# A change to a kernel

A Trainium2 kernel in Tile. Each change is traced through the code before it is run; then its result is given, and at the end why.

## The inputs

From the reference program:

~~~python
D_MODEL = 1024
BATCH = 1
SEQ = 128
DEPTH = 2
DEC_BATCH = 1
DEC_SEQ = 512
PAST_LEN = 128
N_GROUPS = 4
GROUP_W = D_MODEL // N_GROUPS
HEAD_DIM = 64
CONV_CH = GROUP_W
CONV_WIDTH = 3
SGU_W = GROUP_W
SGU_HEADS = SGU_W // HEAD_DIM
CHUNK = 128
MLA_HEADS = 4
MLA_NOPE = 64
MLA_ROPE = 32
MLA_V = GROUP_W // MLA_HEADS
MLA_Q_LORA = D_MODEL // 4
MLA_KV_LORA = D_MODEL // 8
SWA_HEADS = GROUP_W // HEAD_DIM
SWA_KV_HEADS = 2
SWA_GROUP = SWA_HEADS // SWA_KV_HEADS
SWA_WINDOW = 128
SWA_BLOCK = 128
Q_BLOCK = 128
MLP_HIDDEN = 4 * D_MODEL
GRID_W = 64
ROPE_THETA = 10000.0
EPS = 1e-6
N_MOD = 6
IN_COLS = 3 * CONV_CH + 2 * SGU_W + MLA_Q_LORA + MLA_KV_LORA + MLA_ROPE + (SWA_HEADS + 2 * SWA_KV_HEADS) * HEAD_DIM
MLA_SCALE = (MLA_NOPE + MLA_ROPE) ** -0.5
SWA_SCALE = HEAD_DIM ** -0.5
NEG_INF = -1e30
kernel_name = 'hybrid_flow_prefix_step'
~~~

The reference program's inputs, by name, type and shape:

~~~text
x_prompt: float32 [1, 128, 1024]
x_sample: float32 [1, 512, 1024]
cache_mla_ckv: float32 [1, 2, 128, 128]
cache_mla_kpe: float32 [1, 2, 128, 32]
cache_swa_k: float32 [1, 2, 128, 2, 64]
cache_swa_v: float32 [1, 2, 128, 2, 64]
c: float32 [1, 1024]
c_ctx: float32 [1024]
w_ada: float32 [2, 1024, 6144]
b_ada: float32 [2, 6144]
norm1: float32 [2, 1024]
norm2: float32 [2, 1024]
w_in: float32 [2, 1024, 2208]
conv_w: float32 [2, 3, 256]
sgu_norm: float32 [2, 256]
sgu_w: float32 [2, 4, 128, 128]
sgu_b: float32 [2, 4, 128]
mla_q_norm: float32 [2, 256]
mla_w_q_up: float32 [2, 256, 384]
mla_kv_norm: float32 [2, 128]
mla_w_kv_up: float32 [2, 128, 512]
swa_sink: float32 [2, 4]
w_out: float32 [2, 1024, 1024]
mlp_w1: float32 [2, 1024, 4096]
mlp_w2: float32 [2, 4096, 1024]
final_norm: float32 [1024]
~~~

## The kernel

This version passes the check below. Parts that the changes do not touch are left out, as marked.

~~~python
from contextlib import ExitStack
import numpy as np
import concourse.bass as bass
import concourse.tile as tile
from concourse import mybir
from concourse._compat import with_exitstack
from concourse.masks import make_identity
F32 = mybir.dt.float32
F32R = mybir.dt.float32r
BF16 = mybir.dt.bfloat16
AF = mybir.ActivationFunctionType
ALU = mybir.AluOpType
AX = mybir.AxisListType
PSUM = bass.MemoryType.PSUM
D = 1024
KT = 8
LAT = 512
CTX = 128
TOK = LAT + CTX
DEPTH = 2
HID = 4096
EPS = 1e-6
MLA_SCALE = 96 ** -0.5
SWA_SCALE = 0.125
GELU_C = 0.044715
K_FIRST = (0, 1, 2, 3, 6, 7, 4, 5)
K_PAIRS = (0, 4, 1, 5, 2, 6, 3, 7)
NB = 4
C1 = ((1, 1),)
C2 = ((1, 1, 0), (1, 0, 0))
GELU_S = float(np.sqrt(2.0 / np.pi))
HALVES = ((0, 384), (384, 256))
HT = TOK // 2
REGIONS = (((0, 384, 0),), ((384, 128, 0), (512, 128, 1)))
U_SQ, U_SK, U_AC, U_AX, U_AB = 0, 2, 3, 5, 7
U_W1 = 9
U_W2 = 41
N_UNITS = 73
V_BADA, V_N1, V_N2, V_QN, V_CW, V_SB, V_END = 0, 48, 56, 64, 66, 72, 76
R_KV, R_SG, R_SINK, R_END = 0, 128, 384, 388
@with_exitstack
def step_kernel(ctx, tc, xT, wf, wt, wt3, wo1, wo2, wq, wkvs, wada, wnat, wnat2, vec, rows, fnorm, cvec, cache, kpec,
                masks, rope_s, rope_q, rope_k, o_y, o_ckv, o_kpe, o_k, o_v):
    nc = tc.nc
    const = ctx.enter_context(tc.tile_pool(name="const", bufs=1))
    pool_a = ctx.enter_context(tc.tile_pool(name="pa", bufs=12))
    pool_b = ctx.enter_context(tc.tile_pool(name="pb", bufs=6))
    pool_p = ctx.enter_context(tc.tile_pool(name="pp", bufs=5))
    rawp = ctx.enter_context(tc.tile_pool(name="raw", bufs=3))
    hlp = ctx.enter_context(tc.tile_pool(name="hl", bufs=4))
    t2 = ctx.enter_context(tc.tile_pool(name="t2", bufs=3))
    sm = ctx.enter_context(tc.tile_pool(name="sm", bufs=2))
    mm = ctx.enter_context(tc.tile_pool(name="mm", bufs=2, space=PSUM))
    fl = ctx.enter_context(tc.tile_pool(name="fl", bufs=2, space=PSUM))
    s2 = ctx.enter_context(tc.tile_pool(name="s2", bufs=2, space=PSUM))
    phase = {}
    def open_phase(name, **pools):
        phase["stack"] = ExitStack()
        for key, bufs in pools.items():
            phase[key] = phase["stack"].enter_context(
                tc.tile_pool(name=f"{key}_{name}", bufs=bufs, reuse_waits="tile"))
    def close_phase():
        phase.pop("stack").close()
    uid = [0]
    def nm(s):
        uid[0] += 1
        return f"{s}_{uid[0]}"
    turn = [0]
    def bank(s="bk", which=None):
        if which is None:
            which = turn[0]
            turn[0] ^= 1
        return (mm, fl)[which].tile([128, 512], F32, tag=("mm", "fl")[which], name=nm(s))
    def bank2(s="bk2"):
        return s2.tile([128, 2, 512], F32, tag="s2", name=nm(s))
    def ta(shape, s, dt=F32R):
        return pool_a.tile(shape, dt, tag="a", name=nm(s))
    def tb(shape, s, dt=F32R):
        return pool_b.tile(shape, dt, tag="b", name=nm(s))
    def tp(shape, s):
        return pool_p.tile(shape, F32, tag="p", name=nm(s))
    def tt(shape, s, dt=F32R):
        return phase["pt"].tile(shape, dt, tag="t", name=nm(s))
    def pair():
        return [ta([128, 2, TOK], "y") for _ in range(2)]
    def tmp2(shape, s):
        return t2.tile(shape, F32, tag="t2", name=nm(s))
    def f(ap):
        return ap.bitcast(F32)
    x = const.tile([128, KT, TOK], F32, name="x")
    cb = const.tile([128, 2, D], F32, name="cb")
    cs = const.tile([128, 2, KT], F32, name="cs")
    nc.sync.dma_start(out=cs, in_=cvec)
    vecs = []
    for l in range(DEPTH):
        vecs.append(const.tile([128, V_END], F32, name=f"vec{l}"))
# ... lines 97 to 99 left out
    ident = const.tile([128, 128], F32, name="ident")
    make_identity(nc, ident)
    ones = const.tile([128, 1], F32, name="ones")
    nc.vector.memset(ones, 1.0)
    mhalf = const.tile([128, 8], F32, name="mhalf")
    nc.gpsimd.memset(mhalf, -0.5)
    fn = const.tile([128, KT], F32, name="fn")
    def late_consts():
        nc.sync.dma_start(out=vecs[1], in_=vec[1])
        nc.sync.dma_start(out=fn, in_=fnorm)
    ce = const.tile([128, 2, KT], F32, name="ce")
# ... lines 111 to 114 left out
    def broadcast_c():
        for g in range(2):
            for j in range(2):
                ps = bank("cb")
                for i in range(4):
                    k = 4 * j + i
                    nc.tensor.matmul(ps[:, 128 * i:128 * (i + 1)], lhsT=cs[:, g, k:k + 1].to_broadcast([128, 128]),
                                     rhs=ident, start=True, stop=True)
                nc.scalar.copy(cb[:, g, 512 * j:512 * (j + 1)], ps)
    modt = [const.tile([128, 2, 48], F32, name=f"mod{l}") for l in range(DEPTH)]
    mods = [[modt[l][:, g, :] for g in range(2)] for l in range(DEPTH)]
    gains = [[[const.tile([128, KT], F32, name=f"gain{l}{g}{n}") for n in range(2)] for g in range(2)]
             for l in range(DEPTH)]
    def ada_tile(l, ct, pool=None):
        raw = pool([128, D], "adaw", F32) if pool else rawp.tile([128, D], F32, tag="raw", name=nm("adaw"))
        nc.sync.dma_start(out=raw, in_=wada[l, ct])
        junk = bank2("junk").rearrange("p a b -> p (a b)")
        for g in range(2):
            nc.vector.tensor_tensor_reduce(
                out=raw if g else junk, in0=raw, in1=cb[:, g, :], op0=ALU.mult, op1=ALU.add, scale=1.0,
                scalar=vecs[l][:, V_BADA + ct:V_BADA + ct + 1], accum_out=mods[l][g][:, ct:ct + 1])
        v, k = divmod(ct, KT)
        if v in (1, 4):
            gain(l, v // 4, k, 1)
    def gain(l, n, k, w):
        base, c0 = (V_N1, V_N2)[n], (KT, 4 * KT)[n] + k
        for g in range(2):
            nc.vector.scalar_tensor_tensor(
                out=gains[l][g][n][:, k:k + w], in0=mods[l][g][:, c0:c0 + w], scalar=1.0,
                in1=vecs[l][:, base + k:base + k + w], op0=ALU.add, op1=ALU.mult)
    class AdaRows:
        def __init__(self, k0, nk):
            self.k0, self.nk = k0, nk
            self.ps = bank2("adar") if nk == 4 else bank("adar").rearrange("p (v n) -> p v n", v=2)
        def step(self, k, raw):
            w = 128 * self.nk
            for v in range(2):
                nc.tensor.matmul(self.ps[0:2, v, :], lhsT=cs[:, :, k], rhs=raw[:, w * v:w * v + w],
                                 start=(k == 0 and (v == 0 or self.nk == 4)),
                                 stop=(k == KT - 1 and (v == 1 or self.nk == 4)))
        def finish(self):
            k0, nk = self.k0, self.nk
            r = ta([128, 2, 128 * nk], "adas", F32)
            nc.scalar.copy(r[0:2], self.ps[0:2])
            pt = bank("adat")
# ... lines 160 to 165 left out
                nc.vector.tensor_tensor(
                    out=modt[0][:, :, c0:c0 + nk].rearrange("p g k -> p k g"),
                    in0=pt[:, 2 * nk * v:2 * nk * (v + 1)].rearrange("p (k g) -> p k g", g=2),
                    in1=vecs[0][:, V_BADA + c0:V_BADA + c0 + nk].unsqueeze(2).to_broadcast([128, nk, 2]), op=ALU.add)
            gain(0, 0, k0, nk)
    def ada_stream():
        for v in range(2, 6):
            for k in range(KT):
                yield 0, v * KT + k
        for v in (0, 1, 3, 4, 5, 2):
            for k in range(KT):
                yield 1, v * KT + k
    ada_it = ada_stream()
    def ada_steps(n, pool=None):
        for _ in range(n):
            t = next(ada_it, None)
            if t is not None:
                ada_tile(*t, pool)
    def load_unit(src, n=1024, pool=False):
        raw = rawp.tile([128, 1024], F32, tag="raw", name=nm("raw"))
        nc.sync.dma_start(out=raw[:, :n], in_=src)
        hl = hlp.tile([128, 2, 1024], F32R, tag="hl", name=nm("hl"))
        nc.scalar.copy(hl[:, 0, :n], raw[:, :n])
        (nc.gpsimd if pool else nc.vector).tensor_sub(hl[:, 1, :n], raw[:, :n], f(hl[:, 0, :n]))
        return hl
    def transpose(out, src):
        nc.tensor.transpose(out, src, ident)
    def mm3(out, lhs, rhs, start, stop, more=False):
        nc.tensor.matmul(out, lhsT=lhs[0], rhs=rhs[0], start=start, stop=False, skip_group_check=more)
        nc.tensor.matmul(out, lhsT=lhs[0], rhs=rhs[1], start=False, stop=False, skip_group_check=more)
        nc.tensor.matmul(out, lhsT=lhs[1], rhs=rhs[0], start=False, stop=stop, skip_group_check=more)
    def split(h_out, l_out, src):
        nc.scalar.copy(h_out, src)
        nc.vector.tensor_sub(l_out, src, f(h_out))
    class Norm:
        def __init__(self):
            self.rb = None
            self.s = tp([128, TOK], "ss")
        def add(self, k, t0, n, pool=False):
            if k == 0:
                nc.scalar.activation(self.s[:, t0:t0 + n], x[:, k, t0:t0 + n], AF.Square)
                return
            sq = tmp2([128, 384], "sq")
            nc.scalar.activation(sq[:, :n], x[:, k, t0:t0 + n], AF.Square)
            (nc.gpsimd if pool else nc.vector).tensor_add(self.s[:, t0:t0 + n], self.s[:, t0:t0 + n], sq[:, :n])
        def start(self):
            for k in range(KT):
                for t0, n in HALVES:
                    self.add(k, t0, n)
            self.rb = tp([128, TOK], "rbs")
            for half in range(2):
                rb = self.rstd(half)
                t0, n = HALVES[half]
                nc.scalar.copy(self.rb[:, t0:t0 + n], rb[:, :n])
        def rstd(self, half):
            t0, n = HALVES[half]
            nt = n // 128
            two = bank2("rb")
            rb, ps = two[:, 0, :], two[:, 1, :]
            for i in range(nt):
                nc.tensor.matmul(ps[:, i:i + 1], lhsT=self.s[:, t0 + 128 * i:t0 + 128 * (i + 1)],
                                 rhs=ones, start=True, stop=True)
            st = sm.tile([128, 2, 4], F32, tag="nst", name=nm("nst"))
# ... lines 229 to 236 left out
    def first_modulate():
# ... lines 238 to 242 left out
        for k in range(KT):
            raw = (tb if k % 2 == 0 or k >= 6 else tt)([128, D], "adan", F32)
            nc.sync.dma_start(out=raw, in_=wnat[k])
            ar.step(k, raw)
        ts = [None] * KT
        for i in range(3):
            two = ta([128, 2, TOK], "xr", F32)
            ts[2 * i], ts[2 * i + 1] = two[:, 0, :], two[:, 1, :]
        ts[6], ts[7] = tp([128, TOK], "xr"), tp([128, TOK], "xr")
        for k in range(KT):
            nc.vector.tensor_mul(ts[k], x[:, k, :], norm.rb)
        ar.finish()
        for k in (6, 7):
            ada_tile(0, k, tb)
            ada_tile(0, KT + k, tb)
        ar = AdaRows(4, 2)
        for k in range(0, KT, 2):
            raw = tb([128, 2, 512], "adan", F32)
            nc.sync.dma_start(out=raw, in_=wnat2[:, k:k + 2, :])
            for i in range(2):
# ... lines 263 to 271 left out
        late_consts()
        return h
    class Modulate:
        def __init__(self, norm, l, which):
            self.norm, self.l, self.which, self.sh = norm, l, which, (0, 24)[which]
            self.h, self.rb = [None] * KT, [None] * 2
            self.hf = None
        def step(self, half, k):
            if half == 0:
                self.h[k] = ta([128, 2, TOK], "h")
            if k == 0:
                self.rb[half] = self.norm.rstd(half)
            b0 = HALVES[half][0]
            t = tmp2([128, 384], "mt")
            for t0, n, g in REGIONS[half]:
                o = t0 - b0
                nc.vector.scalar_tensor_tensor(
                    out=t[:, o:o + n], in0=x[:, k, t0:t0 + n], scalar=gains[self.l][g][self.which][:, k:k + 1],
                    in1=self.rb[half][:, o:o + n], op0=ALU.mult, op1=ALU.mult)
            for t0, n, g in REGIONS[half]:
                o = t0 - b0
                shift = mods[self.l][g][:, self.sh + k:self.sh + k + 1]
                hh = self.h[k][:, 0, t0:t0 + n]
                nc.scalar.activation(hh, t[:, o:o + n], AF.Identity, bias=shift)
                if self.hf is not None and self.hf[k % 4] is not None:
                    nc.scalar.activation(self.hf[k % 4][:, k // 4, t0:t0 + n], t[:, o:o + n], AF.Identity,
                                         bias=shift)
                nc.vector.scalar_tensor_tensor(
                    out=self.h[k][:, 1, t0:t0 + n], in0=t[:, o:o + n], scalar=shift,
                    in1=f(hh), op0=ALU.add, op1=ALU.subtract)
    class Final:
        def __init__(self, norm):
            self.norm, self.rb, self.h = norm, [None] * 2, None
        def step(self, half, k):
            t0, n = HALVES[half]
            if k == 0:
                self.rb[half] = self.norm.rstd(half)
            if k % 2 == 0:
                self.y = ta([128, 2, 384], "yo", F32)
            nc.vector.scalar_tensor_tensor(out=self.y[:, k % 2, :n], in0=x[:, k, t0:t0 + n], scalar=fn[:, k:k + 1],
                                           in1=self.rb[half][:, :n], op0=ALU.mult, op1=ALU.mult)
            if k % 2:
                (nc.sync if k % 4 == 1 else nc.scalar).dma_start(out=o_y[:, k - 1:k + 1, t0:t0 + n],
                                                                 in_=self.y[:, :, :n])
    class Blocks(Modulate):
        def keep(self):
            self.hf = [cb.rearrange("p a b -> p (a b)")[:, :2 * TOK].rearrange("p (a b) -> p a b", a=2)
                       if self.l == DEPTH - 1 else None]
            self.hf += [tb([128, 2, TOK], "hf", F32) for _ in range(3)]
        def keep_rest(self):
            if self.hf[0] is None:
                self.hf[0] = phase["me"].tile([128, 2, TOK], F32, tag="s", bufs=2, name=nm("hf"))
                n = HALVES[0][1]
                for z in range(2):
                    nc.vector.tensor_add(self.hf[0][:, z, :n], f(self.h[4 * z][:, 0, :n]), f(self.h[4 * z][:, 1, :n]))
        def sums(self, s):
            if s == 0:
                self.op = {k: [None] * 4 for k in ("b11", "b21", "b22", "t1", "t2", "t3", "t4")}
            op = self.op
            if s % 2 == 0:
                t3 = phase["me"].tile([128, 2, 2, HT], F32R, tag="t3", bufs=1, name=nm("t3")) if s else \
                    tb([128, 2, 2, HT], "t3")
                for k, two in (("t2", ta([128, 2, 2, HT], "t2")), ("t3", t3), ("t1", ta([128, 2, 2, HT], "t1"))):
                    op[k][s], op[k][s + 1] = two[:, 0], two[:, 1]
            h1, h2 = self.h[s], self.h[4 + s]
            op["b11"][s], op["b21"][s], op["b22"][s] = h1[:, :, :HT], h2[:, :, :HT], h2[:, :, HT:]
            op["t4"][s] = h1[:, :, HT:]
            fx = self.hf[s]
            b11, b12, b21, b22 = fx[:, 0, :HT], fx[:, 0, HT:], fx[:, 1, :HT], fx[:, 1, HT:]
            t3, t2_ = tmp2([128, HT], "t3"), tmp2([128, HT], "t2")
            nc.vector.tensor_sub(t3, b12, b22)
            nc.vector.tensor_sub(b12, b11, b12)
            nc.vector.tensor_add(t2_, b22, b12)
            nc.vector.tensor_sub(b21, b21, t2_)
            for k, src in (("t2", t2_), ("t3", t3), ("t1", b12), ("t4", b21)):
                split(op[k][s][:, 0, :], op[k][s][:, 1, :], src)
    def act(h, k, t0, n):
        return h[k][:, 0, t0:t0 + n], h[k][:, 1, t0:t0 + n]
    def gate_add(ps, m, half, l, gate, norm):
        b0 = HALVES[half][0]
        for t0, n, g in REGIONS[half]:
            nc.vector.scalar_tensor_tensor(
                out=x[:, m, t0:t0 + n], in0=ps[:, t0 - b0:t0 - b0 + n],
                scalar=mods[l][g][:, gate + m:gate + m + 1], in1=x[:, m, t0:t0 + n],
                op0=ALU.mult, op1=ALU.add)
        if norm is not None:
            norm.add(m, *HALVES[half], m < 6)
    def layer(l, h, next_norm, nxt):
        vl = vecs[l]
        lay = phase["lay"]
        wide = tt([128, 768], "wide", F32)
        nc.sync.dma_start(out=wide, in_=masks)
        msk = lay.tile([128, 768], BF16, tag="msk", name=nm("msk"))
        nc.vector.tensor_copy(msk, wide)
        rq = lay.tile([128, TOK], F32, tag="rq", name=nm("rq"))
        nc.sync.dma_start(out=rq, in_=rope_q)
        row = lay.tile([128, R_END], F32, tag="row", name=nm("row"))
        nc.sync.dma_start(out=row, in_=rows[l].partition_broadcast(128))
        nsink = lay.tile([128, 4], F32, tag="nsink", name=nm("nsink"))
        nc.vector.tensor_scalar_mul(nsink, row[:, R_SINK:R_SINK + 4], -1.0)
        sink = row[:, R_SINK:R_SINK + 4]
        def tm_block(srcs, kn, cols, evac):
            seq = (0, 1, 3, 2) if l == 0 else (0, 1, 2, 3)
            us = {i: load_unit(srcs[i], kn * cols, l == 0) for i in seq}
            ks = [i * kn + k for i in seq for k in range(kn)]
            if l == 0:
                ada_steps(4, tt)
            for tiles in ((0, 1, 2), (3, 4)):
                if len(tiles) == 3:
                    pss = {t: bank("tm") for t in tiles}
                else:
                    two = bank2("tm")
                    pss = {t: two[:, i, :] for i, t in enumerate(tiles)}
                for i in seq:
                    u = us[i]
                    for t in tiles:
                        for k in range(kn):
# ... lines 389 to 394 left out
        st = lay.tile([128, 3, 8], F32, tag="st", name=nm("st"))
        rstd = lay.tile([128, 3, 8], F32, tag="rstd", name=nm("rstd"))
        def tm_rstd(kind, tiles, width, pre=1.0):
            a, b = tiles[0], tiles[-1] + 1
            nc.vector.tensor_scalar(out=st[:, kind, a:b], in0=st[:, kind, a:b], scalar1=pre / width,
                                    scalar2=EPS, op0=ALU.mult, op1=ALU.add)
            nc.gpsimd.tensor_tensor(out=rstd[:, kind, a:b], in0=st[:, kind, a:b], in1=mhalf[:, a:b], op=ALU.pow)
        def sumsq(kind, t, src):
            junk = tmp2([128, 256], "junk")
            nc.scalar.activation(junk[:, :src.shape[-1]], src, AF.Square, accum_out=st[:, kind, t:t + 1])
# ... lines 405 to 435 left out
        def gelu2(out, ps):
            a = tmp2([128, 256], "ga")
            nc.scalar.activation(a, ps, AF.Square)
            nc.vector.scalar_tensor_tensor(out=a, in0=a, scalar=1.0 / GELU_C, in1=ps, op0=ALU.add, op1=ALU.mult)
            nc.scalar.activation(a, a, AF.Tanh, scale=GELU_S * GELU_C)
            nc.vector.scalar_tensor_tensor(out=out, in0=a, scalar=1.0, in1=ps, op0=ALU.add, op1=ALU.mult)
        def evac_u(t, ps):
# ... lines 443 to 452 left out
            if t == 4:
                nc.sync.dma_start(out=o_ckv[l], in_=ckv[:, 4, :])
        kw = tb([128, 2, TOK], "kw")
        vw = tb([128, 5, 2, 2, 64], "vw")
        vctx = lay.tile([128, 128], F32, tag="vctx", name=nm("vctx"))
        slot_of = (0, 1, 3, 4)
# ... lines 459 to 479 left out
        tm_block([wt3[l, i] for i in range(4)], 2, 288, evac_q)
        ws = load_unit(wkvs[l, :, 512:1024], 512)
        wsH, wsL = (ws[:, s, 0:512].rearrange("p (h q) -> p h q", h=4) for s in range(2))
        for hd in range(4):
# ... lines 484 to 487 left out
            nc.vector.scalar_tensor_tensor(
                out=u_t[:, :, d0:d0 + 64], in0=ps[:, :320].rearrange("p (t d) -> p t d", t=5),
                scalar=vl[:, V_SB + hd:V_SB + hd + 1], in1=u_t[:, :, d0:d0 + 64],
                op0=ALU.add, op1=ALU.mult)
        fillers = [wf[l, U_SK], wf[l, U_SQ], wf[l, U_SQ + 1]]
        fillers += [wf[l, un + c] for c in range(2) for un in (U_AC, U_AX, U_AB)] + [wo1[l, m] for m in range(8)]
        loaded = []
        def next_unit():
            while fillers and len(loaded) < 2:
                src = fillers.pop(0)
                loaded.append(load_unit(src, src.shape[-1]))
            return loaded.pop(0)
        def fm_tile():
            u = next_unit()
            out = []
            for t0, n in HALVES:
                ps = bank("fm", 1)
                for k in range(KT):
                    mm3(ps[:, :n], (u[:, 0, 128 * k:128 * (k + 1)], u[:, 1, 128 * k:128 * (k + 1)]),
                        act(h, k, t0, n), k == 0, k == KT - 1)
                out.append(ps)
                if t0 == 0:
                    yield
            ada_steps(1)
            return out
        def run(gen):
            for _ in gen:
                pass
        rs = tt([128, 2, LAT], "rs", F32)
        nc.sync.dma_start(out=rs, in_=rope_s)
        cc = tp([128, 2, 128], "cc")
        nc.sync.dma_start(out=cc, in_=cache[l, :, 1:3, :])
        qw = [tb([128, 2, TOK], "qw") for _ in range(2)]
        xc = lay.tile([128, 3, 128], F32, tag="xc", name=nm("xc"))
        split(kw[:, 0, 256:384], kw[:, 1, 256:384], cc[:, 0, :])
        split(vw[:, 2, :, 0, :], vw[:, 2, :, 1, :], cc[:, 1, :].rearrange("p (n d) -> p n d", n=2))
        def qk(i):
            pss = yield from fm_tile()
            raw, tmp = tp([128, LAT], "fr"), tp([128, LAT], "ft")
            sc = -SWA_SCALE if i < 2 else 1.0
            nc.scalar.activation(raw[:, 0:384], pss[0][:, 0:384], AF.Copy, scale=sc)
# ... lines 529 to 542 left out
        def sgu_fm():
            for c in range(2):
                for t0, n in HALVES:
                    ps = bank("sgut", 1)
                    for i in range(n // 128):
                        transpose(ps[:, 128 * i:128 * (i + 1)], u_t[:, t0 // 128 + i, 128 * c:128 * (c + 1)])
                    yield
                    nc.scalar.activation(y_sgu[c][:, 0, t0:t0 + n], ps[:, :n], AF.Copy, scale=0.5)
                    nc.vector.scalar_tensor_tensor(
                        out=y_sgu[c][:, 1, t0:t0 + n], in0=ps[:, :n], scalar=0.5,
                        in1=f(y_sgu[c][:, 0, t0:t0 + n]), op0=ALU.mult, op1=ALU.subtract)
        y_conv = pair()
        cbuf = [None] * 4
        def conv_c(c):
            pc = yield from fm_tile()
            t, y = tt([128, TOK], "ct", F32), tp([128, TOK], "cy")
            cbuf[2 * c], cbuf[2 * c + 1] = t, y
            for (t0, n), ps in zip(HALVES, pc):
                nc.scalar.copy(t[:, t0:t0 + n], ps[:, :n])
        def conv_x(c):
            t, y = cbuf[2 * c], cbuf[2 * c + 1]
            px = yield from fm_tile()
            for (t0, n), ps in zip(HALVES, px):
                nc.vector.tensor_mul(t[:, t0:t0 + n], t[:, t0:t0 + n], ps[:, :n])
            w = vl[:, V_CW + 3 * c:V_CW + 3 * c + 3]
            nc.scalar.activation(y, t, AF.Copy, scale=w[:, 1:2])
            for a, b in ((0, LAT), (LAT, TOK)):
                nc.vector.scalar_tensor_tensor(out=y[:, a + 1:b], in0=t[:, a:b - 1], scalar=w[:, 0:1],
                                               in1=y[:, a + 1:b], op0=ALU.mult, op1=ALU.add)
                nc.vector.scalar_tensor_tensor(out=y[:, a:b - 1], in0=t[:, a + 1:b], scalar=w[:, 2:3],
                                               in1=y[:, a:b - 1], op0=ALU.mult, op1=ALU.add)
        def conv_b(c):
            y = cbuf[2 * c + 1]
            pb = yield from fm_tile()
            for (t0, n), ps in zip(HALVES, pb):
                nc.vector.tensor_mul(y[:, t0:t0 + n], y[:, t0:t0 + n], ps[:, :n])
            split(y_conv[c][:, 0, :], y_conv[c][:, 1, :], y)
        y_swa = pair()
        RNG = ((0, 3), (0, 4), (1, 4), (2, 3))
        MSK = (384, 128, 128, 0)
        ORDER = ((0, 1, 2, 3), (2, 3, 4, 1))
        def finish(pv, dst, kt, r0, q0, n):
            yt = tmp2([128, 256], "yt")
            r = slice(r0, r0 + 64)
            nc.scalar.copy(yt[0:64, :n], pv[64:128, :n])
            nc.vector.tensor_add(yt[r, :n], pv[0:64, :n], yt[0:64, :n])
            split(dst[kt][r, 0, q0:q0 + n], dst[kt][r, 1, q0:q0 + n], yt[r, :n])
        PS, PTS = {}, {}
        def swa_front(i):
# ... lines 592 to 594 left out
            S = bank2("S")
            P = PS[i] = [tp([128, 512], "P") for _ in range(2)]
            a = sm.tile([128, 4, 2], F32, tag="as", name=nm("as"))
# ... lines 598 to 617 left out
        def swa_back(i):
            hq, hf = divmod(i, 2)
            n, g = divmod(hq, 2)
            P = PS.pop(i)
            PT = [tt([128, 2, 2, 256], "PT") for _ in range(2)]
# ... lines 623 to 645 left out
        def ctx_softmax(S, P, snk):
            a = sm.tile([128, 4, 4], F32, tag="ac", name=nm("ac"))
# ... lines 648 to 665 left out
        def ctx_transpose(P):
            ps = bank("ptc", 0)
            for i in range(4):
                transpose(ps[:, 128 * i:128 * i + 128], P[:, i, :])
            nc.scalar.copy(P.rearrange("p a b -> p (a b)"), ps)
        def swa_ctx_front():
            S2 = bank2("sc")
            S = [S2[:, i // 2, 128 * (i % 2):128 * (i % 2) + 128] for i in range(4)]
            for hq in range(4):
                n, g = divmod(hq, 2)
                r = slice(64 * n, 64 * n + 64)
                nc.tensor.matmul(S[hq], lhsT=xc[r, g, :], rhs=xc[r, 2, :], start=True, stop=True)
            P = PS["ctx"] = tt([128, 4, 128], "pc", F32)
            ctx_softmax(S, P, True)
            yield
        def swa_ctx_back():
            P = PS.pop("ctx")
            ctx_transpose(P)
            yield
            pv = bank("pvc", 0).rearrange("p (n q) -> p n q", n=4)
            for hq in range(4):
                n, g = divmod(hq, 2)
                nc.tensor.matmul(pv[64 * g:64 * g + 64, n, :], lhsT=vctx[:, 64 * n:64 * n + 64],
                                 rhs=P[:, hq, :], start=True, stop=True)
            for n in range(2):
                split(y_swa[n][:, 0, LAT:], y_swa[n][:, 1, LAT:], pv[:, n, :])
        def out_tile(m, half, parts, nrm):
            t0, n = HALVES[half]
            ps = bank("out", 1)
            for i, (k, u, c0) in enumerate(parts):
                mm3(ps[:, :n], (u[:, 0, c0:c0 + 128], u[:, 1, c0:c0 + 128]), act(ys, k, t0, n),
                    i == 0, i == len(parts) - 1)
            gate_add(ps, m, half, l, 16, nrm)
        def parts1(u):
            return [(k, u, 128 * k) for k in range(6)]
        def out1(m):
            parts = parts1(next_unit())
            out_tile(m, 0, parts, None)
            if m < NB:
                yield
                out_tile(m, 1, parts, None)
            if l == 0 and m < 7:
                ada_steps(1)
        up = {}
        cqT = [ta([128, 2, TOK], "cqT") for _ in range(2)]
        def mla_cq():
            for c in range(2):
                for t0, n in HALVES:
                    ps = bank("cqt", 0)
                    for i in range(n // 128):
                        transpose(ps[:, 128 * i:128 * (i + 1)], cq[:, t0 // 128 + i, 128 * c:128 * (c + 1)])
                    g = vl[:, V_QN + c:V_QN + c + 1]
                    nc.scalar.activation(cqT[c][:, 0, t0:t0 + n], ps[:, :n], AF.Copy, scale=g)
                    nc.vector.scalar_tensor_tensor(
                        out=cqT[c][:, 1, t0:t0 + n], in0=ps[:, :n], scalar=g, in1=f(cqT[c][:, 0, t0:t0 + n]),
                        op0=ALU.mult, op1=ALU.subtract)
                    yield
        ckvT = ta([128, 2, TOK], "ckvT")
        ckx = lay.tile([128, 2, 128], F32R, tag="ckx", name=nm("ckx"))
        kx = lay.tile([128, 4, 128], F32, tag="kx", name=nm("kx"))
        qx = lay.tile([128, 4, 128], F32, tag="qx", name=nm("qx"))
        vm = [ta([128, 5, 2, 2, 64], "vm") for _ in range(2)]
        vmx = lay.tile([128, 256], F32, tag="vmx", name=nm("vmx"))
        kk = [tb([128, 2, TOK], "kk") for _ in range(2)]
        NOPE = (slice(0, 64), slice(64, 128))
        ROPE = (slice(64, 128), slice(0, 64))
# ... lines 732 to 812 left out
        def mla_front(i):
            hd, hf = divmod(i, 2)
            ke, qq = kk[hd % 2], qqs[hd]
            P = PS[i] = [tp([128, TOK], "Pm") for _ in range(2)]
            a = sm.tile([128, 4, 2], F32, tag="as", name=nm("as"))
            for j in range(2):
                c = 2 * hf + j
                S = bank2("S")
# ... lines 821 to 830 left out
        def mla_back(i):
            hd, hf = divmod(i, 2)
            P = PS.pop(i)
            PT = [tt([128, 2, 2, 256], "PTm") for _ in range(3)]
            for b in range(3):
                ps = bank("pt", 0)
                nk = 2 if b < 2 else 1
                for i in range(nk):
                    kt = 2 * b + i
                    for j in range(2):
                        transpose(ps[:, 256 * i + 128 * j:256 * i + 128 * j + 128],
                                  P[j][:, 128 * kt:128 * kt + 128])
                split(PT[b][:, 0, 0:nk].rearrange("p a b -> p (a b)"),
                      PT[b][:, 1, 0:nk].rearrange("p a b -> p (a b)"), ps[:, :256 * nk])
                if b:
                    yield
            pv = bank("pv", 0)
            seq = [(s, kt) for kt in range(4) for s in range(2)] + [(1, 4), (0, 4)]
            for z, (s, kt) in enumerate(seq):
                v = vm[hd // 2][:, kt, hd % 2]
                lhs = v.rearrange("p s d -> p (s d)") if s == 0 else v[:, 0, :]
                nc.tensor.matmul(pv[0:128 if s == 0 else 64, 0:256], lhsT=lhs, rhs=PT[kt // 2][:, s, kt % 2, :],
                                 start=(z == 0), stop=(z == len(seq) - 1))
            finish(pv, y_mla, hd // 2, 64 * (hd % 2), 256 * hf, 256)
        def mla_ctx_front():
            S = bank2("sc")[:, 0, :].rearrange("p (h k) -> p h k", h=4)
            for hd in range(4):
                nc.tensor.matmul(S[:, hd, :], lhsT=qx[:, hd, :], rhs=kx[:, hd, :], start=True, stop=True)
            P = PS["ctx"] = tp([128, 4, 128], "pc")
            ctx_softmax(S, P, False)
            yield
        def mla_ctx_back():
            P = PS.pop("ctx")
            ctx_transpose(P)
            yield
            pv = bank("pvc", 0).rearrange("p (n q) -> p n q", n=4)
            for hd in range(4):
                r0 = 64 * (hd % 2)
                nc.tensor.matmul(pv[r0:r0 + 64, hd // 2, :], lhsT=vmx[:, 64 * hd:64 * hd + 64],
                                 rhs=P[:, hd, :], start=True, stop=True)
            for n in range(2):
                split(y_mla[n][:, 0, LAT:], y_mla[n][:, 1, LAT:], pv[:, n, :])
        qqs = [None] * 4
        def q_pair(pair):
            for i in range(2):
                qqs[2 * pair + i] = (tb if pair == 0 else ta)([128, 2, LAT], "qq")
            yield from mla_q(pair, qqs[2 * pair:2 * pair + 2])
        y_mla = []
        def side():
            yield from qk(1)
            yield
            for c in range(2):
                yield from conv_c(c)
                yield
                yield from conv_x(c)
                yield
                yield from conv_b(c)
                yield
        def pairs(fronts, backs, fill, counts):
            run(fronts[0])
            for i, back in enumerate(backs):
                if i + 1 < len(fronts):
                    run(fronts[i + 1])
                n = counts[i % len(counts)]
                for z in range(len(n)):
                    for _ in range(n[z]):
                        next(fill, None)
                    next(back, None)
                run(back)
        def load_up():
            up["kv"] = load_unit(wkvs[l, :, 0:512], 512)
            up["q"] = load_unit(wq[l])
        run(qk(2))
        run(qk(0))
# ... lines 905 to 910 left out
        for piece in (mla_ckv(), mla_cq(), mla_kpe(), mla_k(0), q_pair(0), mla_v()):
            run(piece)
        y_mla.extend(tb([128, 2, TOK], "ymla") for _ in range(2))
        ys = y_conv + y_sgu + y_swa + y_mla
        def side2():
            for m in range(8):
                yield from out1(m)
                yield
        def second():
            run(mla_k(1))
            run(q_pair(1))
            yield from mla_front(4)
        s_ = side2()
        pairs([mla_front(i) for i in range(4)] + [second(), mla_front(5), mla_ctx_front(), mla_front(6), mla_front(7)],
              [mla_back(i) for i in range(6)] + [mla_ctx_back(), mla_back(6), mla_back(7)], s_, C2)
        run(s_)
        norm2 = Norm()
        mod = Blocks(norm2, l, 1)
        uo = [load_unit(wo2[l, i]) for i in range(2)]
        def parts2(m):
            return [(6 + k, uo[m // 4], 512 * k + 128 * (m % 4)) for k in range(2)]
        def out2(m, half, parts):
            out_tile(m, half, parts, norm2)
        for m in range(8):
            out2(m, 0, parts2(m))
        for m in range(NB):
            out2(m, 1, parts2(m))
        done = 0
        for m in range(NB, 8):
            out2(m, 1, parts1(load_unit(wo1[l, m], 768)) + parts2(m))
            while m > NB and done * (7 - NB) < 6 * (m - NB):
                if done == 0:
                    mod.keep()
                mod.step(0, K_PAIRS[done])
                done += 1
        mod.step(0, K_PAIRS[6])
        mod.step(0, K_PAIRS[7])
        close_phase()
        open_phase(f"mlp{l}", me=1)
        me = phase["me"]
        class Pair:
            def __init__(self, p):
                self.p = p
                pool = (lambda: me.tile([128, 2, TOK], F32R, tag="u", bufs=2, name=nm("u"))) if p % 3 == 0 \
                    else (lambda: tb([128, 2, TOK], "u"))
                self.u = [pool(), pool()]
                self.r, self.q = [None] * 2, [None] * 2
            def plain(self, us, i, half, tail=None):
                t0, n = HALVES[half]
                ps = bank("w1")
                u, ui = us[i], self.u[i]
                for z, k in enumerate(K_PAIRS):
                    mm3(ps[:, :n], (u[:, 0, 128 * k:128 * (k + 1)], u[:, 1, 128 * k:128 * (k + 1)]),
                        act(mod.h, k, t0, n), z == 0, z == KT - 1)
                r, q = tp([128, 384], "rr")[:, :n], tp([128, 384], "rq")[:, :n]
                hh = ui[:, 0, t0:t0 + n]
                nc.scalar.activation(r, ps[:, :n], AF.Relu)
                nc.scalar.activation(hh, r, AF.Square)
                nc.scalar.activation(q, r, AF.Square)
                nc.vector.tensor_sub(ui[:, 1, t0:t0 + n], q, f(hh))
            def load(self):
                self.raw = []
                for i in range(2):
                    raw = rawp.tile([128, 2, 512], F32, tag="raw", name=nm("raw"))
                    nc.sync.dma_start(out=raw, in_=wf[l, U_W1 + 2 * self.p + i].rearrange("p (a b) -> p a b", a=2))
                    self.raw.append(raw)
            def hl(self, src, n=2):
                t = hlp.tile([128, 2, 2, 512], F32R, tag="hl", name=nm("hl"))
                split(t[:, 0, :n], t[:, 1, :n], src)
                return t
            def w1(self):
                self.wa = self.hl(self.raw[0])
            def w2(self):
                r1, r2 = self.raw
                s23, s14 = (me.tile([128, 2, TOK], F32, tag="s", bufs=2, name=nm("s"))[:, :, :512] for _ in range(2))
                nc.vector.tensor_add(s14[:, 0], r2[:, 0], r2[:, 1])
                nc.vector.tensor_add(s23[:, 0], r1[:, 0], s14[:, 0])
                nc.vector.tensor_add(s23[:, 1], r1[:, 0], r2[:, 0])
                nc.vector.tensor_add(s14[:, 1], r1[:, 1], s23[:, 0])
                self.ws23 = self.hl(s23)
                self.ws14 = self.hl(s14)
                self.w22 = self.hl(r2[:, 1:2], 1)
            def mul(self, ps, w, i, op, start):
                for s in range(4):
                    c = slice(128 * s, 128 * s + 128)
                    b = mod.op[op][s]
                    mm3(ps, (w[:, 0, i, c], w[:, 1, i, c]), (b[:, 0, :], b[:, 1, :]), start and s == 0, s == 3,
                        not start)
            def first(self):
                self.a = bank("qa")[:, :HT]
                self.mul(self.a, self.wa, 0, "b11", True)
                self.q1 = me.tile([128, HT], F32, tag="q1", bufs=1, name=nm("q1"))
                nc.scalar.copy(self.q1, self.a)
            def second(self):
                self.mul(self.a, self.wa, 1, "b21", False)
                self.r[0] = tp([128, TOK], "rr")
                nc.scalar.activation(self.r[0][:, :HT], self.a, AF.Relu)
            def square(self, i):
                r, u = self.r[i], self.u[i]
                nc.scalar.activation(u[:, 0, :], r, AF.Square)
                nc.scalar.activation(r, r, AF.Square)
                nc.vector.tensor_sub(u[:, 1, :], r, f(u[:, 0, :]))
            def rest(self):
                bv = bank("qb")[:, :HT]
                cd = bank2("qcd")
                c, d = cd[:, 0, :HT], cd[:, 1, :HT]
                self.mul(bv, self.ws23, 0, "t2", True)
                v, w = tmp2([128, HT], "V"), tmp2([128, HT], "W")
                nc.vector.tensor_sub(v, bv, self.q1)
                self.mul(c, self.ws23, 1, "t3", True)
                nc.vector.tensor_add(w, c, v)
                self.second()
                self.mul(d, self.ws14, 0, "t1", True)
                r0, r1 = self.r[0], tp([128, TOK], "rr")
                self.r[1] = r1
                nc.vector.tensor_sub(r1[:, HT:], w, d)
                self.mul(c, self.w22, 0, "t4", False)
                nc.vector.tensor_add(r1[:, :HT], c, v)
                nc.scalar.activation(r1, r1, AF.Relu)
                self.square(1)
                self.mul(d, self.ws14, 1, "b22", False)
                nc.vector.tensor_sub(r0[:, HT:], d, v)
                nc.scalar.activation(r0[:, HT:], r0[:, HT:], AF.Relu)
                self.square(0)
        def full(p):
            x_ = Pair(p)
            x_.load()
            x_.w1()
            x_.w2()
            x_.first()
            x_.rest()
            if l == 0:
                ada_steps(2)
            return x_.u
        def mlp2_tile(ut, u, m, half, nrm, go=None):
            t0, n = HALVES[half]
            ps = bank("w2")
            for k in range(4):
                c0 = 256 * k + 128 * (m % 2)
                mm3(ps[:, :n], (u[:, 0, c0:c0 + 128], u[:, 1, c0:c0 + 128]), act(ut, k, t0, n), k == 0, k == 3)
            if go is None:
                gate_add(ps, m, half, l, 40, nrm)
                return
            for a, w, g in REGIONS[half]:
                nc.scalar.activation(go[:, a:a + w], ps[:, a - t0:a - t0 + w], AF.Copy,
                                     scale=mods[l][g][:, 40 + m:41 + m])
            if half:
                nc.gpsimd.dma_start(out=x[:, m, :], in_=go, accum_op=ALU.add)
        def mlp2(j, ut):
            if j < 7:
                for i in range(4):
                    if l == 0:
                        ada_steps(1)
                    u = load_unit(wf[l, U_W2 + 4 * j + i])
                    for m in (2 * i, 2 * i + 1):
                        go = tp([128, TOK], "go") if l == 0 else None
                        for half in range(2):
                            mlp2_tile(ut, u, m, half, None, go)
            else:
                us = [load_unit(wf[l, U_W2 + 4 * j + i]) for i in range(4)]
                for m in range(8):
                    mlp2_tile(ut, us[m // 2], m, 0, next_norm)
                for m in range(8):
                    mlp2_tile(ut, us[m // 2], m, 1, next_norm)
                    if m >= 2:
                        nxt.step(0, m - 2)
                for half, k in ((0, 6), (0, 7)) + tuple((1, k) for k in range(KT)):
                    nxt.step(half, k)
        head = [Pair(p) for p in range(2)]
        ws = [load_unit(wf[l, U_W1 + i], pool=True) for i in range(4)]
        for half in range(2):
            for i in range(4):
                head[i // 2].plain(ws[2 * (i // 2):2 * (i // 2) + 2], i % 2, half)
                if half == 0 and i == 0:
                    mod.keep_rest()
                    for k in K_PAIRS:
                        mod.step(1, k)
        us = head[0].u + head[1].u
        for s in range(4):
            mod.sums(s)
        mlp2(0, us)
        us = full(2) + full(3)
        for j in range(1, 8):
            if j < 7:
                nxt_us = full(2 * j + 2)
            mlp2(j, us)
            if j < 7:
                us = nxt_us + full(2 * j + 3)
        close_phase()
        del phase["me"]
    open_phase("mix0", lay=1, pt=3)
    h = first_modulate()
    for l in range(DEPTH):
        if l:
            open_phase(f"mix{l}", lay=1, pt=3)
        norm = Norm()
        nxt = Modulate(norm, l + 1, 0) if l + 1 < DEPTH else Final(norm)
        layer(l, h, norm, nxt)
        h = nxt.h
def _rope(dim):
    rows = LAT // 64
    row = np.repeat(np.arange(rows, dtype=np.float32), 64)
    col = np.tile(np.arange(64, dtype=np.float32), rows)
    half = dim // 2
# ... lines 1115 to 1120 left out
    sign[2 * q:3 * q] = -1
    return np.cos(ang).astype(np.float32), (np.sin(ang) * sign).astype(np.float32)
def _fm(v):
    return np.swapaxes(v.reshape(v.shape[:-1] + (-1, 128)), -1, -2)
def _units(w, kts, cols):
    return w.reshape(kts, 128, cols).transpose(1, 0, 2).reshape(128, kts * cols)
def _pack(inp):
    c = np.ascontiguousarray
# ... lines 1129 to 1132 left out
    ab, ac, ax, u, v, cq, ckv, kpe, sq, sk, sv = np.split(
        w_in, np.cumsum([256, 256, 256, 256, 256, 256, 128, 32, 256, 128]), axis=-1)
    wf = np.empty((DEPTH, N_UNITS, 128, 1024), np.float32)
    wt = np.empty((DEPTH, 2, 4, 128, 768), np.float32)
    wt3 = np.empty((DEPTH, 4, 128, 576), np.float32)
    wo1 = np.empty((DEPTH, 8, 128, 768), np.float32)
    wo2 = np.empty((DEPTH, 2, 128, 1024), np.float32)
    wq = np.empty((DEPTH, 128, 1024), np.float32)
    wkvs = np.empty((DEPTH, 128, 1024), np.float32)
    for l in range(DEPTH):
        s4 = sq[l].reshape(D, 2, 2, 64)
        for g in range(2):
            wf[l, U_SQ + g] = _units(s4[:, :, g, :].reshape(D, 128), KT, 128)
        wf[l, U_SK] = _units(sk[l], KT, 128)
        for i in range(2):
            s = slice(128 * i, 128 * i + 128)
# ... lines 1149 to 1196 left out
    a["kpec"] = c(np.tile(inp["cache_mla_kpe"][0].transpose(0, 2, 1), (1, 4, 1)))
# ... lines 1198 to 1214 left out
_ORDER = ["xT", "wf", "wt", "wt3", "wo1", "wo2", "wq", "wkvs", "wada", "wnat", "wnat2", "vec", "rows", "fnorm", "cvec", "cache", "kpec",
          "masks", "rope_s", "rope_q", "rope_k"]
_OUTS = [(128, KT, TOK), (DEPTH, 128, 128), (DEPTH, 128, 32), (DEPTH, 128, 128), (DEPTH, 128, 128)]
def kernel(**inputs):
# ... lines 1219 to 1223 left out
    for name in _ORDER:
        arr = packed[name]
        arrays[f"in_{name}"] = arr
        args.append(nc.dram_tensor(f"in_{name}", arr.shape, mybir.dt.from_np(arr.dtype), kind="ExternalInput").ap())
    for i, shape in enumerate(_OUTS):
        args.append(nc.dram_tensor(f"out_{i}", shape, F32, kind="ExternalOutput").ap())
# ... lines 1230 to 1238 left out
~~~

## The check

Each version is built for the chip and then run in the instruction-level simulator with its race detector on. The run must end, and the outputs must be finite and agree with the reference within bounds. A version can fail by a data race, a semaphore race, a deadlock, NaN or inf, wrong values, a read of memory that it has not written, or a refusal by the build. The simulator fills memory that was never written with NaN and refuses most reads of bytes that still belong to an earlier tile. Tile gives a tile its slot at its first write; tiles of one tag take their slots in the order in which the code first writes them, while other ready work may be reordered; a deadlock over slots is found when the kernel is built. The race detector takes semaphore waits and drains, with what follows from them, as order. Queue order serves between TensorE's matmuls and transposes, except in the row-tile case below; on another engine it does not order a compute instruction's write after an earlier compute instruction's read, whatever the distance. It also counts as data races, when nothing orders them, two engines on one PSUM bank and 32-partition quadrant, reads included; two matmuls from different row tiles of one tiling mode into one bank and quadrant; and two Pool instructions in which different Q7 cores both read or both write the same 16 partitions, the cores being counted from each operand's start partition. A wait on an engine's compute instruction covers its earlier compute instructions. Most reads of SBUF or PSUM bytes last written under another tensor's name are refused, padding included.

## Change 1, to the kernel above

~~~diff
--- before.py
+++ after.py
@@ -172,9 +172,8 @@
         for v in range(2, 6):
             for k in range(KT):
                 yield 0, v * KT + k
-        for v in (0, 1, 3, 4, 5, 2):
-            for k in range(KT):
-                yield 1, v * KT + k
+        for ct in range(48):
+            yield 1, ct
     ada_it = ada_stream()
     def ada_steps(n, pool=None):
         for _ in range(n):
@@ -293,7 +292,7 @@
                 shift = mods[self.l][g][:, self.sh + k:self.sh + k + 1]
                 hh = self.h[k][:, 0, t0:t0 + n]
                 nc.scalar.activation(hh, t[:, o:o + n], AF.Identity, bias=shift)
-                if self.hf is not None and self.hf[k % 4] is not None:
+                if self.hf is not None:
                     nc.scalar.activation(self.hf[k % 4][:, k // 4, t0:t0 + n], t[:, o:o + n], AF.Identity,
                                          bias=shift)
                 nc.vector.scalar_tensor_tensor(
@@ -315,15 +314,8 @@
                                                                  in_=self.y[:, :, :n])
     class Blocks(Modulate):
         def keep(self):
-            self.hf = [cb.rearrange("p a b -> p (a b)")[:, :2 * TOK].rearrange("p (a b) -> p a b", a=2)
-                       if self.l == DEPTH - 1 else None]
+            self.hf = [cb.rearrange("p a b -> p (a b)")[:, :2 * TOK].rearrange("p (a b) -> p a b", a=2)]
             self.hf += [tb([128, 2, TOK], "hf", F32) for _ in range(3)]
-        def keep_rest(self):
-            if self.hf[0] is None:
-                self.hf[0] = phase["me"].tile([128, 2, TOK], F32, tag="s", bufs=2, name=nm("hf"))
-                n = HALVES[0][1]
-                for z in range(2):
-                    nc.vector.tensor_add(self.hf[0][:, z, :n], f(self.h[4 * z][:, 0, :n]), f(self.h[4 * z][:, 1, :n]))
         def sums(self, s):
             if s == 0:
                 self.op = {k: [None] * 4 for k in ("b11", "b21", "b22", "t1", "t2", "t3", "t4")}
@@ -336,8 +328,13 @@
             h1, h2 = self.h[s], self.h[4 + s]
             op["b11"][s], op["b21"][s], op["b22"][s] = h1[:, :, :HT], h2[:, :, :HT], h2[:, :, HT:]
             op["t4"][s] = h1[:, :, HT:]
-            fx = self.hf[s]
-            b11, b12, b21, b22 = fx[:, 0, :HT], fx[:, 0, HT:], fx[:, 1, :HT], fx[:, 1, HT:]
+            if self.hf is None:
+                fx = [tp([128, TOK], "hf") for _ in range(2)]
+                for z, hz in enumerate((h1, h2)):
+                    nc.vector.tensor_add(fx[z], f(hz[:, 0, :]), f(hz[:, 1, :]))
+            else:
+                fx = [self.hf[s][:, z, :] for z in range(2)]
+            b11, b12, b21, b22 = fx[0][:, :HT], fx[0][:, HT:], fx[1][:, :HT], fx[1][:, HT:]
             t3, t2_ = tmp2([128, HT], "t3"), tmp2([128, HT], "t2")
             nc.vector.tensor_sub(t3, b12, b22)
             nc.vector.tensor_sub(b12, b11, b12)
@@ -508,7 +505,8 @@
                 out.append(ps)
                 if t0 == 0:
                     yield
-            ada_steps(1)
+            if l == 0:
+                ada_steps(1)
             return out
         def run(gen):
             for _ in gen:
@@ -704,7 +702,7 @@
             if m < NB:
                 yield
                 out_tile(m, 1, parts, None)
-            if l == 0 and m < 7:
+            if l == 0 and m < 3:
                 ada_steps(1)
         up = {}
         cqT = [ta([128, 2, TOK], "cqT") for _ in range(2)]
@@ -925,6 +923,7 @@
               [mla_back(i) for i in range(6)] + [mla_ctx_back(), mla_back(6), mla_back(7)], s_, C2)
         run(s_)
         norm2 = Norm()
+        blocks = l == DEPTH - 1
         mod = Blocks(norm2, l, 1)
         uo = [load_unit(wo2[l, i]) for i in range(2)]
         def parts2(m):
@@ -939,7 +938,7 @@
         for m in range(NB, 8):
             out2(m, 1, parts1(load_unit(wo1[l, m], 768)) + parts2(m))
             while m > NB and done * (7 - NB) < 6 * (m - NB):
-                if done == 0:
+                if done == 0 and blocks:
                     mod.keep()
                 mod.step(0, K_PAIRS[done])
                 done += 1
@@ -948,12 +947,13 @@
         close_phase()
         open_phase(f"mlp{l}", me=1)
         me = phase["me"]
+        J0 = 1 if blocks else 5
         class Pair:
-            def __init__(self, p):
+            def __init__(self, p, u=None):
                 self.p = p
-                pool = (lambda: me.tile([128, 2, TOK], F32R, tag="u", bufs=2, name=nm("u"))) if p % 3 == 0 \
+                pool = (lambda: me.tile([128, 2, TOK], F32R, tag="u", bufs=2, name=nm("u"))) if (p - J0 + 1) % 3 == 0 \
                     else (lambda: tb([128, 2, TOK], "u"))
-                self.u = [pool(), pool()]
+                self.u = u or [pool(), pool()]
                 self.r, self.q = [None] * 2, [None] * 2
             def plain(self, us, i, half, tail=None):
                 t0, n = HALVES[half]
@@ -982,7 +982,8 @@
                 self.wa = self.hl(self.raw[0])
             def w2(self):
                 r1, r2 = self.raw
-                s23, s14 = (me.tile([128, 2, TOK], F32, tag="s", bufs=2, name=nm("s"))[:, :, :512] for _ in range(2))
+                s23 = me.tile([128, 2, 512], F32, tag="s", bufs=2, name=nm("s"))
+                s14 = me.tile([128, 2, 512], F32, tag="s", bufs=2, name=nm("s"))
                 nc.vector.tensor_add(s14[:, 0], r2[:, 0], r2[:, 1])
                 nc.vector.tensor_add(s23[:, 0], r1[:, 0], s14[:, 0])
                 nc.vector.tensor_add(s23[:, 1], r1[:, 0], r2[:, 0])
@@ -1039,9 +1040,16 @@
             x_.w2()
             x_.first()
             x_.rest()
-            if l == 0:
-                ada_steps(2)
             return x_.u
+        def two_plain(j):
+            get = tb if j % 2 == 0 else ta
+            two = [Pair(2 * j + i, [get([128, 2, TOK], "u") for _ in range(2)]) for i in range(2)]
+            for i in range(4):
+                w = load_unit(wf[l, U_W1 + 4 * j + i])
+                for half in range(2):
+                    two[i // 2].plain([w, w], i % 2, half)
+                ada_steps((3, 2, 2, 1)[i] if j == 1 else (2, 2, 1, 1)[i])
+            return two[0].u + two[1].u
         def mlp2_tile(ut, u, m, half, nrm, go=None):
             t0, n = HALVES[half]
             ps = bank("w2")
@@ -1059,13 +1067,13 @@
         def mlp2(j, ut):
             if j < 7:
                 for i in range(4):
-                    if l == 0:
-                        ada_steps(1)
                     u = load_unit(wf[l, U_W2 + 4 * j + i])
                     for m in (2 * i, 2 * i + 1):
                         go = tp([128, TOK], "go") if l == 0 else None
                         for half in range(2):
                             mlp2_tile(ut, u, m, half, None, go)
+                    if l == 0:
+                        ada_steps((2, 1, 1, 1)[i] if j < J0 - 1 else (1, 1, 1, 0)[i])
             else:
                 us = [load_unit(wf[l, U_W2 + 4 * j + i]) for i in range(4)]
                 for m in range(8):
@@ -1076,21 +1084,24 @@
                         nxt.step(0, m - 2)
                 for half, k in ((0, 6), (0, 7)) + tuple((1, k) for k in range(KT)):
                     nxt.step(half, k)
-        head = [Pair(p) for p in range(2)]
+        head = [Pair(p, None if blocks else [tb([128, 2, TOK], "u") for _ in range(2)]) for p in range(2)]
         ws = [load_unit(wf[l, U_W1 + i], pool=True) for i in range(4)]
         for half in range(2):
             for i in range(4):
                 head[i // 2].plain(ws[2 * (i // 2):2 * (i // 2) + 2], i % 2, half)
                 if half == 0 and i == 0:
-                    mod.keep_rest()
                     for k in K_PAIRS:
                         mod.step(1, k)
         us = head[0].u + head[1].u
+        for j in range(J0 - 1):
+            cur = us
+            us = two_plain(j + 1)
+            mlp2(j, cur)
         for s in range(4):
             mod.sums(s)
-        mlp2(0, us)
-        us = full(2) + full(3)
-        for j in range(1, 8):
+        mlp2(J0 - 1, us)
+        us = full(2 * J0) + full(2 * J0 + 1)
+        for j in range(J0, 8):
             if j < 7:
                 nxt_us = full(2 * j + 2)
             mlp2(j, us)
~~~

### Trace

1. The diff in order.
 - `ada_stream`: the layer 1 order becomes ct 0..47.
 - `Modulate.step`: the test on `hf[k % 4]` goes.
 - `keep`/`keep_rest`: `cb` always serves as `hf[0]`, and `keep_rest` goes.
 - `sums`: with `hf is None`, two tag `p` tiles are built from `h`.
 - `fm_tile`: `ada_steps(1)` runs only for l == 0.
 - `out1`: steps for m < 3 instead of m < 7.
 - `mod.keep()` runs only in layer 1, and `J0` is 5 for layer 0 and 1 for layer 1.
 - `Pair` takes an optional `u`, and its tag rule shifts by `J0 - 1`.
 - `w2`: the tag `s` tiles shrink to [128, 2, 512].
 - `full` loses `ada_steps(2)`, and `two_plain` is new with its own steps.
 - `mlp2`: the steps move after each pair of m, with new counts.
 - The head pairs of layer 0 use tag `b`, and a loop over `J0 - 1` is added.

2. `sums` in layer 0. `h` tiles hold the high part in plane 0 and the low part in plane 1. `tensor_add(fx[z], f(hz[:, 0, :]), f(hz[:, 1, :]))` reads all 640 columns. Half 0 is written by `mod.step(0, k)` for all eight k, and half 1 inside the head loop, both earlier in code. Operands are SBUF fp32 on Vector. Each `sums(s)` takes two `p` slots of five and ends its reads in the four `split` calls, so the slots turn over. Closed.

3. `hf` in layer 1. `done == 0 and blocks` calls `keep()` before the first step, so all four entries exist before `self.hf[k % 4][:, k // 4, ...]` is indexed. In layer 0 `hf` stays None. `cb` is overwritten only in layer 1, after every `ada_tile` in code order, since all step calls that layer 1 can reach are now guarded or in an empty loop. Closed by `range(J0 - 1)` being `range(0)` there.

4. Tag `b` (6 slots) in layer 0.
 - Head 4; `two_plain(2)` 4, the head being released by `mlp2(0, cur)`, which is written before it.
 - `two_plain(4)` 4, plus `t3` 1 = 5.
 - After `mlp2(4)`: `full(10)` has (10-4)%3 = 0, so tag `u`; `full(11)` and `full(12)` take 2 each, with `t3` 5.
 - `full(13)` takes tag `u` once `mlp2(5)` has read pair 10. `full(14)` needs 2 beside pair 12 and `t3`: 5. `full(15)` comes after `mlp2(6)`: 5.
 No cycle appears.

5. Tag `a` (12 slots) in layer 0. `mod.h` holds 8 and `two_plain(1)` 4, so 12. `two_plain(3)` writes after `mlp2(1)` has read the first four. `sums` needs `t2` and `t1` for s = 0 and s = 2, 4 in all, after `mlp2(3)`. The next layer's `h` tiles come in `mlp2(7)`, after `full(15)` has read every operand. Twelve is met but never passed.

6. Tag `hl` (4 slots). The head holds four units; `two_plain` loads one unit, uses it for both halves, then loads the next. `plain([w, w], i % 2, half)` indexes `us[i]` with i in 0..1, both valid. `head` in layer 1 has `u=None`, so it uses `pool()` as before. Tag `s` becomes smaller, and its shapes fit the `[:, 0]` and `[:, 1]` uses. Closed.

7. Adaptive columns for layer 0. The stream gives 32 tiles of layer 0 (v = 2..5), then 48 of layer 1: 80. The token-major columns are 256+256+256+128+32+128 = 1056 = 384+384+288, so `tm_block` is called three times, giving 12. `fm_tile` serves nine fillers (three for `qk`, six for conv): 9. `out1` gives m = 0, 1, 2: 3. The sum is 24, exactly v = 2, 3, 4, which `gate_add` at 16+m, the shift at 24+k and the gains need before `mod.step`. The old count, 12+9+7 = 28, was exactly what the old `mlp2(0)` needed by its fourth step (32), so the count agrees with the passing code. `two_plain(1)` gives 3+2+2+1 = 8, total 32: column 47 of layer 0 is ready before `mlp2(0)`. Closed.

8. Does the stream finish layer 1? The remaining calls in layer 0 are:
 - `two_plain(2)`, `(3)`, `(4)`: 2+2+1+1 = 6 each, 18.
 - `mlp2(0..3)`: `j < J0 - 1 = 4`, 2+1+1+1 = 5 each, 20.
 - `mlp2(4)`, `(5)`, `(6)`: 1+1+1+0 = 3 each, 9.
 - `mlp2(7)` and `full`: none.
 The total is 47 against 48. The stream stands at 79 of 80; ct = 47 of layer 1 is not produced. The old code made 28 + 14*2 + 7*4 = 84 calls in layer 0, so it had four to spare there.

9. Could layer 1 make up the last one? `tm_block` has `if l == 0`, `out1` has `if l == 0 and m < 3`, `mlp2` has `if l == 0`, and `two_plain` is not entered. `fm_tile` would have drawn it in the first `qk(2)`, but the hunk adds `if l == 0:`. No printed line draws it. Parts of `mla_*`, `swa_*` and the lines around the `pairs` call are left out, so an unseen step there cannot be excluded.

10. Who reads column 47? In layer 1, `mlp2(j, ut)` has `go = None`, and `gate_add(ps, 7, half, 1, 40, nrm)` takes `mods[1][g][:, 47:48]` as its scalar for both g. `modt[1]` is a `const` tile whose only printed writer for layer 1 is `accum_out` of `ada_tile`. Column 47 keeps its initial fill, NaN. The first such read is in `mlp2(0)` of layer 1 at m = 7, which makes x[:, 7, :] NaN; `norm.add(7, ...)` then carries it into the final rstd and so into all of `o_y`. The bytes belong to no earlier tile, so the fault shows as NaN and not as a refusal.

11. Slots, operands and sums close. The one finding is the count of 79 draws for 80 tiles, certain on every schedule if the left-out lines hold no further step. The forecast is a NaN, arising from the gate column 47 of layer 1, with a plain unwritten-read report as the nearest alternative.

Verdict before the run: it produces NaN or inf (chance of passing: 20 in 100).

### Result

The version read memory that it had not written, or went out of bounds.

~~~text
RuntimeError: Attempt to read data for sbuf tensor mod1_115 (id: 17) accessed memory that's uninitialized
~~~

## Trying a fix

Steps 8 and 10 found this fault. The message's `mod1_115` is `modt[1]`, whose gate column 47 is the tile left undrawn; `id: 17` only identifies the tensor. The repair needs one more draw in layer 0, and the zero in `(1, 1, 1, 0)[i]` is where the change withheld it.

~~~diff
--- before.py
+++ after.py
@@ -1074,5 +1074,5 @@
                             mlp2_tile(ut, u, m, half, None, go)
                     if l == 0:
-                        ada_steps((2, 1, 1, 1)[i] if j < J0 - 1 else (1, 1, 1, 0)[i])
+                        ada_steps((2, 1, 1, 1)[i] if j < J0 - 1 else 1)
             else:
                 us = [load_unit(wf[l, U_W2 + 4 * j + i]) for i in range(4)]
~~~

From 70 draws before `mlp2(4)`, the counts become 74, 78 and then 80 inside `mlp2(6)`; the last two calls find the stream empty. Column 47 is thus written before layer 1, while `cb` is intact. Each draw takes one `raw` slot and one `s2` slot after the units are used, so no new cycle appears. The remaining risk is a fault hidden by the first. Chance of passing: 87 in 100.

The patched version passed the check.

The pass bears out the missing draw; the patched version was not run on a chip. It cures the fault: column 47 is computed while `cb` is intact, and the calls now ask for 82 items against 80. It gives up the drawless last units of `mlp2(4)` and `mlp2(5)`; the last two calls of `mlp2(6)` find nothing. "The repair needs one more draw in layer 0" is false: an unguarded `fm_tile` draw in layer 1, before `keep()`, would serve too.

## Why change 1 failed

The deciding rule, that a read needs a prior write, comes from the check; that the write is missing comes from counting the draws of `ada_stream` in the code. On a chip (not run) the gate would be whatever bytes SBUF held, so x[:, 7, :] would be spoiled.

Before the change, layer 0 asked for at least 84 items, so the stream ran out there with its last column written.

The trace in hindsight. The cause was found, but the forecast outcome was not right: NaN was forecast, and the run stopped on an uninitialized read. Steps 7 and 8 decided the cause, and 79 against 80 recounts correctly.

Step 10 is false: "so the fault shows as NaN and not as a refusal". The true outcome is a refused read of never-written bytes; that no earlier tile owned them does not exempt them. Step 11 repeats the error, ranking the "plain unwritten-read report" second.

Step 7's twelve rests on two `tm_block` calls in left-out lines, inferred from 1056 columns. Step 9 left open an unseen draw; the message, with a patched version whose only effective addition is one draw, makes that very unlikely.

To carry over. When a change moves, guards or changes the number of draws from a shared generator that fills a table, add up every draw against the number of items and name the first reader of the last item. If that item is never written, expect this check to report an uninitialized read before any NaN reaches an output.
